# A change to a kernel

A Trainium2 kernel in raw Bass. Each change is traced through the code before it is run; then its result is given, and at the end why.

## The inputs

From the reference program:

~~~python
D_MODEL = 1024
BATCH = 1
SEQ = 256
DEPTH = 2
N_MIXERS = 2
N_RET_LAYERS = (DEPTH + 1) // 2
N_MLA_LAYERS = DEPTH // 2
ROPE_BASE = 10000.0
NORM_EPS = 1e-6
RET_HEADS = 4
RET_QK_DIM = D_MODEL // RET_HEADS
RET_V_DIM = 2 * RET_QK_DIM
RET_WIDTH = RET_HEADS * RET_V_DIM
RET_CHUNK = 128
MLA_HEADS = 16
MLA_NOPE = 128
MLA_ROPE = 64
MLA_V = 128
Q_LORA = 3 * D_MODEL // 4
KV_LORA = D_MODEL // 4
MLA_WIDTH = MLA_HEADS * MLA_V
Q_BLOCK = 128
PLE_DIM = 256
DEPTH_2 = 1
CONV_CH = D_MODEL // 2
CONV_K = 31
CONV_GROUPS = 8
POOL_CH = D_MODEL // 2
POOL_WINDOWS = (2, 4, 8, 16)
N_POOL_GROUPS = len(POOL_WINDOWS)
POOL_GROUP_CH = POOL_CH // N_POOL_GROUPS
POOL_GROUP_OUT = D_MODEL // N_POOL_GROUPS
N_BRANCH = 2
COL_A_VAL = CONV_CH
COL_A_GATE = 2 * CONV_CH
COL_POOL = 2 * CONV_CH + POOL_CH
COL_GATE_A = COL_POOL + D_MODEL
IN_COLS = COL_POOL + N_BRANCH * D_MODEL
D_FF = ((8 * D_MODEL // 3 + 127) // 128) * 128
FFN_K = 3
ALPHA = (2.0 * DEPTH_2) ** 0.25
LN_EPS = 1e-5
def setup_inputs(seed=0):
    out = dict(first_inputs(seed))
    for name, value in second_inputs(seed + 1).items():
        if name != "x":
            out[name + "_2"] = value
    return out
def setup_inputs(seed=0):
    import zlib
    import numpy as np
    out = dict(_drawn_inputs(seed))
    spreads = {}
    factors = {'post_norm_g': 2.781,
     'ret_gn_g': 3.234,
     'mla_q_norm_g': 5.723,
     'mla_kv_norm_g': 3.746,
     'b_ada_2': 8.0,
     'w_dw_a_2': 3.903,
     'b_dw_a_2': 8.0,
     'ln_a_g_2': 35.102,
     'ln_a_b_2': 64.0,
     'w_pw_a_2': 3.651,
     'pool_scale_2': 64.0,
     'ln1_b_2': 2.856,
     'b_dw_f_2': 27.409,
     'ln2_b_2': 2.832}
    for name, (base, spread) in spreads.items():
        noise = np.random.default_rng([zlib.crc32(name.encode()), seed]).standard_normal(out[name].shape)
        drawn = base * np.exp(spread * noise) if base else spread * noise
        out[name] = __import__('jax').numpy.asarray(drawn.astype(out[name].dtype))
    for name, factor in factors.items():
        out[name] = (out[name] * factor).astype(out[name].dtype)
    return out
~~~

## The kernel

This version passes the check below. Parts that the changes do not touch are left out, as marked.

~~~python
from contextlib import ExitStack
import numpy as np
import concourse.bass as bass
from concourse import mybir
F32 = mybir.dt.float32
F32R = mybir.dt.float32r
I32 = mybir.dt.int32
ALU = mybir.AluOpType
AX_X = mybir.AxisListType.X
ACT = mybir.ActivationFunctionType
P = 128
T = 256
D = 1024
# ... lines 14 to 16 left out
RET_HEADS, RET_V = 4, 512
# ... lines 18 to 21 left out
FF_TILES = 22
SCALE = (MLA_NOPE + MLA_ROPE) ** -0.5
ALPHA = 2.0 ** 0.25
RMS_EPS, LN_EPS = 1e-6, 1e-5
# ... lines 26 to 34 left out
NCOLS = _n
R_PRE0, R_POST0, R_PRE1, R_QKV, R_POST1, R_LN1G, R_LN1B, R_LN2G, R_LN2B = range(9)
B_HEAD = 0
B_RO = B_HEAD + 12 * RET_HEADS
B_PJ0 = B_RO + 16
B_PG0 = B_PJ0 + 2
B_MIN = B_PG0 + 8
B_MG = B_MIN + 10
B_GRP = B_MG + 4
B_MO = B_GRP + 44
B_PJ1 = B_MO + 16
B_PG1 = B_PJ1 + 2
B_WA = B_PG1 + 8
# ... lines 48 to 50 left out
B_PW = B_POOL + 1
B_WO = B_PW + 4
B_UP = B_WO + 8
B_DN = B_UP + 2 * FF_TILES
B_END = B_DN + FF_TILES
# ... lines 56 to 62 left out
V_KR = V_HEAD + 2 * RET_HEADS
V_WA = V_KR + 2
# ... lines 65 to 71 stand in the diff
ROUND = 1.5 * 2.0 ** 23
PI_IN = 3.1415925
def program(nc, x_in, p_in, pos_in, cols_in, rows_in, mask_in, tri_in, cnt_in, ident_in, ada_in, w, out):
    ctx = ExitStack()
    with ctx:
        def sb(name, shape, dt=F32):
            return ctx.enter_context(nc.sbuf_tensor(name, shape, dt))
        def sem(name):
            return ctx.enter_context(nc.semaphore(name))
        raw = sb("raw", [P, RING, 1024])
        whi = sb("whi", [P, RING, 1024], F32R)
        wlo = sb("wlo", [P, RING, 1024], F32R)
        ada_raw = sb("ada_raw", [P, 2, 1024])
        ada_acc = sb("ada_acc", [P, 2, 1024])
        X = sb("X", [P, 2, D])
        H = sb("H", [P, DT, 2, T], F32R)
        Y = sb("Y", [P, FF_TILES, 2, T], F32R)
        S = sb("S", [P, 4, 2, T], F32R)
# ... lines 90 to 92 left out
        Z = sb("Z", [P, DT, T])
        G = sb("G", [P, 16, T])
        praw = sb("praw", [P, 2, T])
        WK = sb("WK", [P, 20, T])
        TAB = sb("TAB", [P, 4, T])
        maskd = sb("maskd", [P, RET_HEADS, T])
        tri = sb("tri", [P, 3 * P])
        cnt = sb("cnt", [P, 4, 16])
        cols = sb("cols", [P, NCOLS])
        ident = sb("ident", [P, P])
        ones = sb("ones", [P, P])
        mod = sb("mod", [P, 48])
        siluc = sb("siluc", [P, 8])
        root = sb("root", [P, T])
        rstd = sb("rstd", [P, T])
# ... lines 108 to 116 stand in the diff
        mv = sb("mv", [P, 2, 2])
        def flat(a):
            return a.rearrange("p a t -> p (a t)")
        WT = flat(Z[:]).rearrange("p (t d) -> p t d", t=2)
        ROW_A, ROW_B, ROW_C, ROW_D = (flat(G[:, 4 * n:4 * n + 4, :]) for n in range(4))
# ... lines 122 to 139 left out
        U = WK[:, 5:10, :].rearrange("p a t -> p (a t)")[:, 0:4 * 272].rearrange("p (c n) -> p c n", c=4)
# ... lines 141 to 147 left out
        posi, posf = WK[:, 0, :].bitcast(I32), G[:, 12, :]
        rk, rt = WK[:, 16:18, :], WK[:, 4:6, :]
        mk, mt, mp = G[:, 8:10, :], G[:, 10:12, :], G[:, 14:16, :]
        PB = [ctx.enter_context(nc.psum_tensor(f"bank{i}", [P, 1024], F32)) for i in range(4)]
# ... lines 152 to 158 left out
        ada_used, mod_psum, mod_done = sem("ada_used"), sem("mod_psum"), sem("mod_done")
        ada_zero = sem("ada_zero")
        in_cols, in_pos, in_const, in_p = sem("in_cols"), sem("in_pos"), sem("in_const"), sem("in_p")
        in_x, in_x1, in_ident = sem("in_x"), sem("in_x1"), sem("in_ident")
        row_spread = sem("row_spread")
        row_a, row_b, row_c, row_d = sem("row_a"), sem("row_b"), sem("row_c"), sem("row_d")
        const_ready = sem("const_ready")
        trig_step, trig_arg, trig_ready = sem("trig_step"), sem("trig_arg"), sem("trig_ready")
        silu_c, mla_arg, mla_step = sem("silu_c"), sem("mla_arg"), sem("mla_step")
# ... lines 168 to 174 stand in the diff
        ln1_done, final = sem("ln1_done"), sem("final")
        rope_tmp, rope_ready = sem("rope_tmp"), sem("rope_ready")
# ... lines 177 to 180 left out
        ph_ready, p_ready, rope_read, mod_one, ci_pad = (sem("ph_ready"), sem("p_ready"), sem("rope_read"), sem("mod_one"),
                                                        sem("ci_pad"))
        sig_ready, x_ready = sem("sig_ready"), sem("x_ready")
# ... lines 184 to 197 left out
        def col(name, t=0, n=1):
            return cols[:, COLS[name] + t:COLS[name] + t + n]
        def dcol(name, t):
            return cols[:, bass.ds(t + COLS[name], 1)] if not isinstance(t, int) else col(name, t)
# ... lines 202 to 205 left out
        def tok(t):
            return slice(P * t, P * t + P)
        def quad(b, q):
            return b[:, 512 * q:512 * q + 512].rearrange("p (k m) -> p k m", k=4)
        def over(a, n):
            return a.unsqueeze(1).to_broadcast([P, n, T])
# ... lines 212 to 214 left out
        def finish(sp):
            for t in range(2):
                for h in range(2):
                    c = slice(512 * h, 512 * h + 512)
                    sp.wait_ge(final, 2 * t + h + 1)
                    sp.dma_start(out[:, t, c], X[:, t, c]).then_inc(stored, 16)
            sp.wait_ge(stored, 16 * 4)
        @block.sync
        def _(sp):
            def load(base, src, n, per=0, i=0):
                s = base % RING
                sp.wait_ge(lo_done, base + 1 + per * i)
                sp.dma_start(raw[:, s, 0:n], src).then_inc(raw_loaded[s], 16)
            def load_loop(base, name, count, per, first=0):
                blocks, n = w[name], w[name].shape[2]
                with sp.Fori(0, count) as i:
                    for j in range(per):
                        load(base + j, blocks[bass.ds(per * i + first + j, 1)].rearrange("b p n -> p (b n)"), n, per, i)
            def load_some(base, name, j0, j1):
                blocks, n = w[name], w[name].shape[2]
                for j in range(j0, j1):
                    load(base + j, blocks[j], n)
            def load_all(base, name):
                load_some(base, name, 0, w[name].shape[0])
            def load_row(dst, r, loaded):
# ... lines 240 to 246 stand in the diff
            sp.wait_ge(trig_ready, 2)
            load_row(ROW_A, R_POST0, row_a)
            load_row(ROW_B, R_PRE1, row_b)
            load_row(ROW_C, R_QKV, row_c)
            load_some(B_RO, "ret_out", 12, 16)
            load_all(B_PJ0, "proj0")
            load_loop(B_PG0, "ple_gate0", 2, 4)
            sp.wait_ge(p_ready, 1)
            sp.dma_start(praw[:], p_in[1]).then_inc(in_p, 16)
# ... lines 256 to 269 left out
            with sp.Fori(0, 3) as i:
                load_group(0, i, True)
            load_group(3, 0, False)
            load_some(B_MO, "mla_out", 0, 8)
            sp.wait_ge(mo_gated, MLA_HEADS + 1)
            load_row(ROW_A, R_POST1, row_a)
            load_some(B_MO, "mla_out", 8, 16)
            load_all(B_PJ1, "proj1")
            load_loop(B_PG1, "ple_gate1", 2, 4)
# ... lines 279 to 284 left out
            sp.wait_ge(merged_t, 4)
# ... lines 286 to 294 left out
        def _(pe):
# ... lines 296 to 414 left out
            pe.wait_ge(row_a, 16)
# ... lines 416 to 418 left out
            last.then_inc(row_spread, 1)
# ... lines 420 to 422 left out
            with pe.Fori(0, RET_HEADS) as i:
                for j in range(4):
                    if j % 2 == 0:
                        b = free_d(V_HEAD + j // 2, 2, i)
                    strip(B_HEAD + j, halves(b)[j % 2], H, 12, i, h_waits(U_PRE0) if j == 0 else ())
# ... lines 428 to 473 left out
            pe.wait_ge(mod_done, 1)
# ... lines 475 to 479 left out
            token_pass(B_MIN, 0, 0, H, 0, 4, tile_waits(U_PRE1, 0))
            turn_tile(U_PRE1, 1, WT, PB[1])
            mod_columns(2, 1, M1)
            token_pass(B_MIN, 1, 0, H, 0, 4, tile_waits(U_PRE1, 1))
            pe.wait_ge(mod_done, 2)
# ... lines 485 to 589 left out
            pe.wait_ge(mod_done, 3)
# ... lines 591 to 597 left out
            pe.wait_ge(mod_done, 3)
            mod_row(2, PB[3])
            pe.wait_ge(mod_done, 4)
# ... lines 601 to 634 left out
            both_tokens(B_WO, 0, H, 4, 4, [(merged_lo, j + 1) for j in range(4)])
            token_pass(B_WO, 0, 1, H, 0, 4)
            token_pass(B_WO, 1, 1, H, 0, 4)
            turn_tile(U_LNB, 0, WT, PB[2])
            turn_tile(U_LNB, 1, WT, PB[3])
            strips_a(B_UP, A_UP, 11, U_LNB)
            both_tokens(B_DN, 0, Y, 11, 11, [(fl_ready, j + 1) for j in range(11)])
            both_tokens(B_DN, 1, Y, 11, 7)
            token_pass(B_DN, 0, 1, Y, 7, 11)
            token_pass(B_DN, 1, 1, Y, 7, 11)
        @block.scalar
        def _(act):
            activation = nc.scalar.activation
            def split(base, n=1024, per=0, i=0):
                b = base + AHEAD
                if b >= B_END:
                    return
                s = b % RING
                act.wait_ge(raw_loaded[s], 16 * (b // RING) + 16 + 16 * (per // RING) * i)
                act.wait_ge(pe_done, b + 1 + per * i)
                activation(whi[:, s, 0:n], raw[:, s, 0:n], ACT.Copy).then_inc(hi_done, 1)
# ... lines 656 to 662 left out
            tables = [0]
# ... lines 664 to 671 stand in the diff
                    o = (H[:, 4 * q + k:4 * q + k + n, 0, tok(t)] if dst is None else dst[k])
                    op = activation(o, quad(b, q)[:, k:k + n, :], ACT.Copy)
                op.then_inc(turn_hi, 1)
            def shift_quad(u, t, b, gain, offset):
                zt = WT[:, t, :].rearrange("p (k m) -> p k m", k=8)
                act.wait_ge(turned_psum, 2 * (u + t) + 1)
                for k in range(4):
                    op = activation(zt[:, k, :], b[:, P * k:P * k + P], ACT.Identity, bias=mod[:, offset + k:offset + k + 1],
                                    scale=mod[:, gain + k:gain + k + 1])
# ... lines 681 to 683 left out
            def shifted_hi(u, t):
                zt = WT[:, t, :].rearrange("p (k m) -> p k m", k=8)
                act.wait_ge(shifted_d, u - U_LNA + t + 1)
# ... lines 687 to 714 stand in the diff
                split(bj + 1)
                split(bg)
                for q in range(2):
                    hi_quad(u, 1, q, PB[3])
# ... lines 719 to 733 stand in the diff
                act.wait_ge(in_p, 16 * layer + 16)
                activation(Sh[:, 0:2, :], praw[:], ACT.Copy).then_inc(ph_ready, 1)
# ... lines 736 to 762 stand in the diff
                for j in range(12):
                    split(B_HEAD + j, 1024, 12, i)
                    if j in (0, 5):
                        load_ada(0 if j == 0 else 2, 4, i)
                    if j == 8:
                        used(B_HEAD + 7, 12, i)
                        activation(V[:, 0, :], M0, ACT.Copy).then_inc(v_ready, 1)
                        activation(V[:, 1, :], M1, ACT.Copy).then_inc(v_ready, 1)
                    if j == 10:
                        evac(B_HEAD + 9, 0, SG[:, 0:2, :], ACT.Silu, 12, i)
# ... lines 773 to 775 left out
                    if j == 11:
                        act.wait_ge(gstat, i + 1)
                        activation(root[:], M1[:, 0:T], ACT.Sqrt, bias=col("rms_eps"), scale=1.0 / RET_V).then_inc(groot, 1)
                evac(B_HEAD + 11, 1, SG[:, 2:4, :], ACT.Silu, 12, i)
                act.wait_ge(yf_ready, i + 1)
# ... lines 781 to 790 stand in the diff
            def qkv_squares(t):
                square_sum(PB[2 + t][:, 0:768], WT[:, t, 0:768], ssq[:, t, 0:1])
                square_sum(PB[2 + t][:, 768:1024], WT[:, t, 768:1024], ssq[:, t, 1:2])
            def qkv_hi(t):
                hi_quad(U_QKV, t, 0, PB[2 + t], dst={0: Y[:, 16:20, 0, tok(t)]})
                hi_quad(U_QKV, t, 1, PB[2 + t], ((0, 2), (2, 2)),
# ... lines 797 to 816 left out
            def group(o, i, gates):
# ... lines 818 to 820 left out
                def exps(h):
                    act.wait_ge(s_bias, at(h + 1, 4))
                    s = h % 2
                    activation(SM[:, s, 0:P], SM[:, s, 0:P], ACT.Exp, bias=small[:, s, 2:3], scale=SCALE,
                               accum_out=small[:, s, 4:5]).then_inc(s_exp, 1)
                    activation(SM[:, s, P:P + T], SM[:, s, P:P + T], ACT.Exp, bias=small[:, s, 3:4], scale=SCALE,
# ... lines 827 to 867 left out
                activation(dyn(Yh, 4 * i + 4 * o, 4), YG, ACT.Copy).then_inc(yh_ready, 1)
# ... lines 869 to 876 stand in the diff
            shift_quad(U_LNA, 1, PB[1], 8, 0)
            shifted_hi(U_LNA, 1)
            for n, (o, b) in enumerate(((ROW_G1, PB[3]), (ROW_G2, PB[2]))):
# ... lines 880 to 893 left out
            def tap(k, i=0, per=0):
                if per or k > 5:
                    act.wait_ge(conv_sum, k - 5 + per * i)
                activation(DG[:, k % 6, :], ident[:], ACT.Copy, scale=dcol("dwa", CONV_K * 3 + k + per * i))\
# ... lines 898 to 914 left out
            activation(CO[:, 3, :], M1[:, 0:T], ACT.Identity, bias=col("bdwa", 3)).then_inc(conv_last, 1)
# ... lines 916 to 921 left out
            table(ACT.Sqrt)
            act.wait_ge(stat_ready, 1)
            activation(root[:], M3[:, 0:T], ACT.Sqrt, bias=col("ln_eps"), scale=1.0 / (4 * P)).then_inc(root_done, 1)
            for t in range(4):
                if t % 2 == 0:
                    act.wait_ge(t_ready, t // 2 + 1)
                activation(Z[:, t, :], Z[:, t, :], ACT.Silu, bias=col("lnab", t), scale=col("lnag", t)).then_inc(act_conv, 1)
# ... lines 929 to 931 left out
            for j in range(5):
                if j < 4:
                    split(B_PW + j)
# ... lines 935 to 943 stand in the diff
            split(B_WO + 7)
# ... lines 945 to 953 left out
            def up_pass(o, i):
                def conv_start(f):
                    used(B_UP + 4 * o + 2 * f + 1, 4, i)
                    for n in range(2):
                        x = 4 * i + 4 * o + 2 * f + n
                        activation(CV[:, 2 * f + n, :], GA[f][:, T * n:T * n + T], ACT.Identity,
                                   bias=dcol("bdwf", x), scale=dcol("dwf", x + 2 * 44)).then_inc(cv0, 1)
# ... lines 961 to 974 left out
            with act.Fori(0, 10) as i:
# ... lines 976 to 983 stand in the diff
            stt = nc.vector.scalar_tensor_tensor
            ts = nc.vector.tensor_scalar
            def split(base, n=1024, per=0, i=0):
                b = base + AHEAD
                if b >= B_END:
                    return
                s = b % RING
                dve.wait_ge(hi_done, b + 1 + per * i)
                tt(wlo[:, s, 0:n], raw[:, s, 0:n], f32(whi[:, s, 0:n]), ALU.subtract).then_inc(lo_done, 1)
            def used(base, per=0, i=0):
# ... lines 994 to 1009 stand in the diff
                dve.wait_ge(rope_tmp, tmp_n + per[0] * i)
                dve.wait_ge(free_sem, free_n + per[1] * i)
                tt(dst[:, 0, :], ta[:, 0, :], tb[:, 1, :], ALU.subtract).then_inc(ready, 1)
                tt(dst[:, 1, :], tb[:, 0, :], ta[:, 1, :], ALU.add).then_inc(ready, 1)
                dve.wait_ge(ready, ready_n + per[2] * i)
            steps = [0]
            def step(op):
                steps[0] += 1
                op.then_inc(dve_step, 1)
# ... lines 1019 to 1029 stand in the diff
                dve.wait_ge(turn_hi, 2 * (u + t) + q + 1)
                for k, n in parts:
# ... lines 1032 to 1035 left out
            def lo_tile(u, t, b):
                for q in range(2):
                    lo_quad(u, t, q, b)
            def update(n, h, t, x0):
                dve.wait_ge(sig_ready, x0 + n + 1)
                c = slice(512 * h, 512 * h + 512)
                step(tt(SGT[:, n % 2, :], SGT[:, n % 2, :], PB[t][:, c], ALU.mult))
                tt(X[:, t, c], X[:, t, c], SGT[:, n % 2, :], ALU.add).then_inc(x_ready, 1)
            def half_stats(t, h):
# ... lines 1045 to 1055 stand in the diff
                dve.wait_ge(turned_psum, 2 * (u + t) + 2)
                for k in range(4, 8):
                    op = ts(zt[:, k, :], b[:, P * k:P * k + P], mod[:, gain + k:gain + k + 1],
                            mod[:, offset + k:offset + k + 1], ALU.mult, ALU.add)
                op.then_inc(shifted_d, 1)
            def shifted_lo(u, t):
                zt = WT[:, t, :].rearrange("p (k m) -> p k m", k=8)
                for q in range(2):
                    c = slice(4 * q, 4 * q + 4)
                    dve.wait_ge(turn_hi, 2 * (u + t) + q + 1)
                    tt(H[:, c, 1, tok(t)], zt[:, c, :], f32(H[:, c, 0, tok(t)]), ALU.subtract).then_inc(turn_lo, 1)
            def residual_half(t, h, row):
                c = slice(512 * h, 512 * h + 512)
                step(tt(WT[:, t, c], PB[2 + t][:, c], row[:, c], ALU.mult))
                step(stt(X[:, t, c], X[:, t, c], ALPHA, WT[:, t, c], ALU.mult, ALU.add))
                half_stats(t, h)
            def out_rows(base, ada0, n_root, row, loaded):
                for j in range(13):
                    split(base + j)
                    if j % 4 == 1:
                        ada(ada0 + j // 2, 0, 0, 0, 0, j // 4)
                    if j % 4 == 2:
                        ada(ada0 + j // 2, 1, 0, 0, 0, j // 4)
                    if j == 12:
                        ada(ada0 + 6, 0, 0, 0, 0, 3)
                dve.wait_ge(row_a, loaded)
                post_rows(n_root, 0, row)
                split(base + 13)
                split(base + 14)
# ... lines 1085 to 1108 stand in the diff
            nc.vector.memset(prime[:, 0:1], 0.0).then_inc(pe_done, RING)
            nc.vector.memset(prime[:, 1:2], 0.0).then_inc(lo_done, RING)
            nc.vector.memset(prime[:, 2:3], 0.0).then_inc(act_free, 2)
            nc.vector.memset(prime[:, 3:4], 0.0).then_inc(dve_free, 2)
            nc.vector.memset(prime[:, 4:5], 0.0).then_inc(ada_used, 2)
# ... lines 1114 to 1122 stand in the diff
            def chained(op):
                trig[0] += 1
                op.then_inc(trig_step, 1)
                dve.wait_ge(trig_step, trig[0])
            chained(nc.vector.tensor_copy(posf, posi))
# ... lines 1128 to 1141 stand in the diff
                chained(stt(rt, rk, -c, rt, ALU.mult, ALU.add))
            chained(ts(rt[:, 0, :], rt[:, 0, :], float(np.float32(np.pi / 2)), None, ALU.add))
            ts(rt, rt, PI_IN, -PI_IN, ALU.min, ALU.max).then_inc(trig_arg, 1)
# ... lines 1145 to 1148 left out
            with dve.Fori(0, RET_HEADS) as i:
                def gated(t, b):
                    return stt(YF[:, t, :], b[:, T * (t % 2):T * (t % 2) + T], dcol("gn", 4 * i + t), SG[:, t, :],
                               ALU.mult, ALU.mult)
                for j in range(12):
                    split(B_HEAD + j, 1024, 12, i)
                    if j == 2:
                        used(B_HEAD + 1, 12, i)
                        rope(GD[0], TA, TB, 0, Q, 1, dve_free, V_HEAD + 3, rope_ready, 2, (2, 2, 4), i)
                    if j == 4:
                        used(B_HEAD + 3, 12, i)
# ... lines 1160 to 1182 left out
                nc.vector.reciprocal(rstd[:], root[:]).then_inc(grs, 1)
                dve.wait_ge(grs, i + 1)
                dve.wait_ge(o_free, i + 2)
                tt(YF, YF, over(rstd[:], 4), ALU.mult).then_inc(yf_ready, 1)
# ... lines 1187 to 1210 stand in the diff
            def qkv_lo(t):
# ... lines 1212 to 1233 left out
            def group(o, i, gates):
# ... lines 1235 to 1237 left out
                def masked(h):
# ... lines 1239 to 1242 left out
                    tt(SM[:, s, :], GD[s][:, 0:P + T], tri[:], ALU.add).then_inc(s_masked, 1)
# ... lines 1244 to 1248 left out
                def normed(h):
                    dve.wait_ge(s_exp, at(2 * h + 2, 8))
                    s = h % 2
                    nc.vector.reciprocal(small[:, s, 6:8], small[:, s, 4:6]).then_inc(s_inv, 1)
# ... lines 1253 to 1303 left out
            with dve.Fori(0, 3) as i:
# ... lines 1305 to 1327 stand in the diff
            dve.wait_ge(ci_pad, 1)
            with dve.Fori(0, 2) as i:
                def gated_value(f, i):
                    dve.wait_ge(sgt_ready, 2 * i + f + 1)
                    tt(CI[:, bass.ds(2 * i + f, 1), 30:30 + T], GD[f][:, 0:T].unsqueeze(1), SGT[:, f:f + 1, 0:T],
# ... lines 1333 to 1339 left out
            def taps(k, i=0, per=0):
                for c in range(3):
                    x = CI[:, c, bass.ds(k + per * i, T)]
                    w_tap = dcol("dwa", CONV_K * c + k + per * i)
                    if per == 0 and k == 0:
                        ts(CO[:, c, :], x, w_tap, col("bdwa", c), ALU.mult, ALU.add).then_inc(conv_step, 1)
                    else:
                        dve.wait_ge(conv_step, 3 * k + c - 2 + 3 * per * i)
                        stt(CO[:, c, :], x, w_tap, CO[:, c, :], ALU.mult, ALU.add).then_inc(conv_step, 1)
# ... lines 1349 to 1372 left out
            for p in range(2):
                stt(pair(Z, p), over(M2[:, 0:T], 2), -1.0 / (4 * P), pair(CO, p), ALU.mult, ALU.add).then_inc(centred, 1)
# ... lines 1375 to 1377 left out
            nc.vector.reciprocal(rstd[:], root[:]).then_inc(rstd_ready, 1)
# ... lines 1379 to 1386 left out
            for j in range(6):
                if j < 4:
                    split(B_PW + j)
                if 1 <= j < 5:
# ... lines 1391 to 1394 left out
                    tt(pair(Z, p), pair(Z, p), pair(G, 4 + p), ALU.add).then_inc(merged_t, 1)
# ... lines 1396 to 1399 left out
            for j in range(5):
                split(B_WO + j)
            used(B_WO + 3)
            dve.wait_ge(g_ready, 2)
            residual_half(0, 0, ROW_G1)
# ... lines 1405 to 1411 stand in the diff
                half_stats(t, 1)
                variance(t)
            dve.wait_ge(tok_done, K_WO + 1)
# ... lines 1415 to 1429 stand in the diff
            split(B_WO + 7)
# ... lines 1431 to 1439 left out
            def up_pass(o, i):
                def older_taps(f):
                    for k in (1, 0):
                        for n in range(2):
# ... lines 1444 to 1450 left out
                            stt(CV[:, c, :], UPAD[:, c, k:k + T], dcol("dwf", 4 * i + 4 * o + c + 44 * k), CV[:, c, :],
                                ALU.mult, ALU.add).then_inc(cv_step, 1)
# ... lines 1453 to 1467 left out
            for j in range(2, 13):
                split(B_DN + j)
            used(B_DN + 10)
            residual_half(0, 0, ROW_G2)
            for j in range(13, 16):
                split(B_DN + j)
            residual_half(1, 0, ROW_G2)
            for j in range(16, 19):
# ... lines 1476 to 1482 stand in the diff
                    stt(X[:, t, c], X[:, t, c], rs[:, t, 0:1], ROW_D[:, c], ALU.mult, ALU.add).then_inc(final, 1)
            dve.wait_ge(tok_done, K_DN + 1)
# ... lines 1485 to 1494 stand in the diff
            def chained(op):
                step[0] += 1
                op.then_inc(pool_step, 1)
                pool.wait_ge(pool_step, step[0])
            def angle(op):
                step[0] += 1
                op.then_inc(mla_step, 1)
                pool.wait_ge(mla_step, step[0])
            gts, gtt = nc.gpsimd.tensor_scalar, nc.gpsimd.tensor_tensor
            pows = [0]
            def row_step(op):
                pows[0] += 1
                op.then_inc(pow_step, 1)
# ... lines 1508 to 1517 stand in the diff
                row_step(gts(ve[:, t, 0:1], ve[:, t, 0:1], 1.0 / D, RMS_EPS, ALU.mult, ALU.add))
                row_root_of(t)
            def root_of_latents(n, t):
                pool.wait_ge(row_sq, n)
                row_step(gts(ve[:, t, 0:1], ssq[:, t, 0:1], 1.0 / (Q_TILES * P), RMS_EPS, ALU.mult, ALU.add))
                row_step(gts(ve[:, t, 1:2], ssq[:, t, 1:2], 1.0 / (KV_TILES * P), RMS_EPS, ALU.mult, ALU.add))
                row_root_of(t, 2)
            def root_of_variance(n, t, eps):
# ... lines 1526 to 1536 stand in the diff
            angle(gts(mk[:, 1, :], mt[:, 1, :], 1.0 / TWO_PI, None, ALU.mult))
            angle(gts(mk, mk, ROUND, None, ALU.add))
            angle(gts(mk, mk, ROUND, None, ALU.subtract))
            for c in TURN:
                angle(gts(mp, mk, -c, None, ALU.mult))
                angle(gtt(mt, mt, mp, ALU.add))
# ... lines 1543 to 1558 stand in the diff
            pool.wait_ge(act_free, A_WP + 2 + 2)
            for g, window in enumerate(WINDOWS):
                src, shift, n = U[:, g, :], 1, 0
                while shift < window:
                    lo = 2 * shift - 1
                    dst = W1[:, n % 2, :]
                    chained(gtt(dst[:, lo:16 + T], src[:, lo:16 + T], src[:, lo - shift:16 + T - shift], ALU.add))
                    src, shift, n = dst, 2 * shift, n + 1
                chained(gtt(src[:, 16:32], src[:, 16:32], cnt[:, g, :], ALU.mult))
# ... lines 1568 to 1575 stand in the diff
    return a.reshape(a.shape[0] // P, P, a.shape[1] // P, P)
# ... lines 1577 to 1588 left out
def kernel(x, p, positions, pre_norm_g, post_norm_g, ret_w_in, ret_gn_g, ret_w_out, mla_w_in, mla_q_norm_g,
# ... lines 1590 to 1643 left out
    cols = cat([_col(ret_gn_g[0]), _col(b_ada_2[0]), _col(c_2[0]), dwa, _col(b_dw_a_2[0]), _col(ln_a_g_2[0]),
# ... lines 1645 to 1661 left out
~~~

## The check

Each version is built for the chip and then run in the instruction-level simulator with its race detector on. The run must end, and the outputs must be finite and agree with the reference within bounds. A version can fail by a data race, a semaphore race, a deadlock, NaN or inf, wrong values, a read of memory that it has not written, or a refusal by the build. The simulator fills memory that was never written with NaN and refuses most reads of bytes that still belong to an earlier tile. The race detector takes semaphore waits and drains, with what follows from them, as order. Queue order serves between TensorE's matmuls and transposes, except in the row-tile case below; on another engine it does not order a compute instruction's write after an earlier compute instruction's read, whatever the distance. It also counts as data races, when nothing orders them, two engines on one PSUM bank and 32-partition quadrant, reads included; two matmuls from different row tiles of one tiling mode into one bank and quadrant; and two Pool instructions in which different Q7 cores both read or both write the same 16 partitions, the cores being counted from each operand's start partition. A wait on an engine's compute instruction covers its earlier compute instructions. Most reads of SBUF or PSUM bytes last written under another tensor's name are refused, padding included.

## Change 1, to the kernel above

~~~diff
--- before.py
+++ after.py
@@ -65,7 +65,6 @@
 V_POOL = V_WA + 4
 V_PW = V_POOL + 4
 U_PRE0, U_PLE0, U_PRE1, U_QKV, U_PLE1, U_LNA, U_LNB = 0, 2, 4, 6, 8, 10, 12
-N_PRE0, N_POST0, N_PRE1, N_QKV, N_POST1, N_LNA, N_LN1, N_LNB, N_LN2 = 0, 2, 4, 6, 8, 10, 12, 14, 16
 K_RO, K_PG0, K_MIN, K_MO, K_PG1, K_WO, K_DN = 0, 1, 3, 5, 6, 8, 9
 X_PLE0, X_PLE1 = 0, 4
 TURN = (6.28125, float(np.float32(0.0019350051879882812)), 2.0 * np.pi - 6.28125 - 0.0019350051879882812)
@@ -108,9 +107,12 @@
         SGT = sb("SGT", [P, 2, 512])
         small = sb("small", [P, 2, 8])
         prime = sb("prime", [P, 8])
-        warm = sb("warm", [P, 4])
+        warm = sb("warm", [P, 16])
         ssq = sb("ssq", [P, 2, 2])
         ve = sb("ve", [P, 2, 2])
+        rts = sb("rts", [P, 2, 2])
+        pb = sb("pb", [P, 2])
+        eps = sb("eps", [P, 2])
         mhalf = sb("mhalf", [P, 2])
         rs = sb("rs", [P, 2, 2])
         bst = sb("bst", [P, 2, 12])
@@ -168,7 +170,7 @@
         sq_ready, stat_ready, root_done, rstd_ready = sem("sq_ready"), sem("stat_ready"), sem("root_done"), sem("rstd_ready")
         mean_psum, centred, t_ready = sem("mean_psum"), sem("centred"), sem("t_ready")
         tok_done, row_sq, row_root, row_var = sem("tok_done"), sem("row_sq"), sem("row_root"), sem("row_var")
-        pow_step = sem("pow_step")
+        pow_step, act_root, ssq_half = sem("pow_step"), sem("act_root"), sem("ssq_half")
         dve_step, wt_ready, turned_psum, turn_hi, turn_lo = (sem("dve_step"), sem("wt_ready"), sem("turned_psum"),
                                                               sem("turn_hi"), sem("turn_lo"))
         shifted_a, shifted_d, g_psum, g_ready = sem("shifted_a"), sem("shifted_d"), sem("g_psum"), sem("g_ready")
@@ -240,7 +242,10 @@
                 sp.dma_start(dst, rows_in[r].partition_broadcast(P)).then_inc(loaded, 16)
             sp.dma_start(X[:, 0, :], x_in[:, 0, :]).then_inc(in_x, 16)
             sp.dma_start(X[:, 1, :], x_in[:, 1, :]).then_inc(in_x1, 16)
-            load_some(B_HEAD, "head", 0, 12)
+            load_some(B_HEAD, "head", 0, 2)
+            sp.dma_start(cols[:], cols_in).then_inc(in_cols, 16)
+            sp.dma_start(posi, pos_in.partition_broadcast(P)).then_inc(in_pos, 16)
+            load_some(B_HEAD, "head", 2, 12)
             load_loop(B_HEAD + 12, "head", RET_HEADS - 1, 12, 12)
             load_some(B_RO, "ret_out", 0, 12)
             sp.wait_ge(y_ready, RET_HEADS)
@@ -664,8 +669,22 @@
             def table(func):
                 activation(warm[:, tables[0]:tables[0] + 1], ones[:, 0:1], func)
                 tables[0] += 1
+            sums = [0]
             def square_sum(src, o, total):
+                sums[0] += 1
                 activation(o, src, ACT.Square, accum_out=total).then_inc(row_sq, 1)
+            def row_root_of(t, src, size, offset):
+                activation(rts[:, t, 0:1], src, ACT.Sqrt, bias=offset, scale=1.0 / size).then_inc(act_root, 1)
+            def first_half(t):
+                act.wait_ge(row_sq, sums[0])
+                activation(pb[:, t:t + 1], ssq[:, t, 0:1], ACT.Identity, bias=eps[:, 0:1], scale=1.0 / D).then_inc(ssq_half, 1)
+            def root_of_halves(n, t):
+                act.wait_ge(row_sq, sums[0])
+                act.wait_ge(ssq_half, n)
+                row_root_of(t, ssq[:, t, 1:2], D, pb[:, t:t + 1])
+            def var_root(n, t):
+                act.wait_ge(row_var, n)
+                row_root_of(t, mv[:, t, 1:2], 1, eps[:, 1:2])
             def hi_quad(u, t, q, b, parts=((0, 4),), dst=None):
                 act.wait_ge(turned_psum, 2 * (u + t) + q + 1)
                 for k, n in parts:
@@ -687,28 +706,38 @@
                 activation(H[:, 4:8, 0, tok(t)], zt[:, 4:8, :], ACT.Copy).then_inc(turn_hi, 1)
             def dyn(a, t, n):
                 return a[:, bass.ds(t, n), :]
-            def out_rows(base, k, ada0):
+            def out_rows(base, k, ada0, n):
                 def square_half(t, h):
                     c = slice(512 * h, 512 * h + 512)
                     square_sum(PB[2 + t][:, c], WT[:, t, c], ssq[:, t, h:h + 1])
                 for j in range(16):
+                    if j == 6:
+                        table(ACT.Sqrt)
                     if j == 10:
                         used(base + 7)
                         square_half(0, 0)
+                        first_half(0)
                         square_half(1, 0)
+                        first_half(1)
                     if j == 13:
                         act.wait_ge(tok_done, k + 1)
                         square_half(0, 1)
+                        root_of_halves(n + 1, 0)
                     split(base + j)
                     if j % 4 == 0:
                         load_ada(ada0 + j // 2, 0, 0)
                 used(base + 15)
                 square_half(1, 1)
+                root_of_halves(n + 2, 1)
             def sigmoid(n, h, t, x0):
                 if n >= 2:
                     act.wait_ge(x_ready, x0 + n - 1)
                 activation(SGT[:, n % 2, :], PB[2 + t][:, 512 * h:512 * h + 512], ACT.Sigmoid).then_inc(sig_ready, 1)
-            def gate_evac(bj, bg, u, k, x0):
+            def square_x(t, h, x):
+                act.wait_ge(x_ready, x)
+                c = slice(512 * h, 512 * h + 512)
+                square_sum(X[:, t, c], WT[:, t, c], ssq[:, t, h:h + 1])
+            def gate_evac(bj, bg, u, k, x0, squares):
                 split(bj)
                 for q in range(2):
                     hi_quad(u, 0, q, PB[2])
@@ -719,15 +748,23 @@
                 table(ACT.Sigmoid)
                 act.wait_ge(tok_done, k + 1)
                 sigmoid(0, 0, 0, x0)
-                for j in range(1, 4):
-                    split(bg + j)
+                split(bg + 1)
+                if squares:
+                    square_x(0, 0, x0 + 1)
+                split(bg + 2)
+                split(bg + 3)
                 used(bg + 3)
                 sigmoid(1, 0, 1, x0)
                 split(bg + 4)
+                if squares:
+                    square_x(1, 0, x0 + 2)
                 act.wait_ge(tok_done, k + 2)
                 sigmoid(2, 1, 0, x0)
-                for j in range(5, 8):
-                    split(bg + j)
+                split(bg + 5)
+                if squares:
+                    square_x(0, 1, x0 + 3)
+                split(bg + 6)
+                split(bg + 7)
                 used(bg + 7)
                 sigmoid(3, 1, 1, x0)
             def p_hi(layer):
@@ -736,27 +773,30 @@
             def evac(base, f, dst, func, per=0, i=0):
                 used(base, per, i)
                 activation(dst, wide(GA[f % 2]), func).then_inc(act_free, 1)
-            act.dma_start(cols[:], cols_in).then_inc(in_cols, 16)
-            act.dma_start(posi, pos_in.partition_broadcast(P)).then_inc(in_pos, 16)
+            act.dma_start(ROW_A[0:1, :], rows_in[R_PRE0].unsqueeze(0)).then_inc(row_a, 16)
             act.dma_start(ident[:], ident_in).then_inc(in_ident, 16)
-            act.dma_start(ROW_A[0:1, :], rows_in[R_PRE0].unsqueeze(0)).then_inc(row_a, 16)
             act.wait_ge(const_ready, 1)
+            table(ACT.Sqrt)
             for t in range(2):
                 act.wait_ge((in_x, in_x1)[t], 16)
                 square_sum(X[:, t, :], WT[:, t, :], ssq[:, t, 0:1])
+                act.wait_ge(row_sq, t + 1)
+                row_root_of(t, ssq[:, t, 0:1], D, eps[:, 0:1])
             act.dma_start(maskd[:], mask_in).then_inc(in_const, 16)
             act.dma_start(tri[:], tri_in).then_inc(in_const, 16)
             act.dma_start(cnt[:], cnt_in).then_inc(in_const, 16)
             act.dma_start(praw[:], p_in[0]).then_inc(in_p, 16)
+            for q in range(2):
+                hi_quad(U_PRE0, 0, q, PB[2])
             split(-3)
-            for t in range(2):
-                for q in range(2):
-                    hi_quad(U_PRE0, t, q, PB[2 + t])
+            for q in range(2):
+                hi_quad(U_PRE0, 1, q, PB[3])
             split(-2)
             split(-1)
             p_hi(0)
             act.wait_ge(in_cols, 16)
             activation(siluc[:], col("c", 0, 8), ACT.Silu).then_inc(silu_c, 1)
+            table(ACT.Sin)
             act.wait_ge(trig_arg, 1)
             activation(TAB[:, 0:2, :], rt, ACT.Sin).then_inc(trig_ready, 1)
             with act.Fori(0, RET_HEADS) as i:
@@ -781,10 +821,11 @@
                 activation(dyn(Yh, 4 * i, 4), YF, ACT.Copy).then_inc(yh_ready, 1)
             act.wait_ge(mla_arg, 1)
             activation(TAB[:, 2:4, :], mt, ACT.Sin).then_inc(trig_ready, 1)
-            out_rows(B_RO, K_RO, 16)
-            gate_evac(B_PJ0, B_PG0, U_PLE0, K_PG0, X_PLE0)
+            out_rows(B_RO, K_RO, 16, 0)
+            gate_evac(B_PJ0, B_PG0, U_PLE0, K_PG0, X_PLE0, True)
             for q in range(2):
                 hi_quad(U_PRE1, 0, q, PB[0])
+            square_x(1, 1, X_PLE0 + 4)
             split(B_MIN)
             for q in range(2):
                 hi_quad(U_PRE1, 1, q, PB[1])
@@ -869,8 +910,8 @@
             with act.Fori(0, 3) as i:
                 group(0, i, True)
             group(3, 0, False)
-            out_rows(B_MO, K_MO, 40)
-            gate_evac(B_PJ1, B_PG1, U_PLE1, K_PG1, X_PLE1)
+            out_rows(B_MO, K_MO, 40, 2)
+            gate_evac(B_PJ1, B_PG1, U_PLE1, K_PG1, X_PLE1, False)
             act.wait_ge(mod_one, 2)
             shift_quad(U_LNA, 0, PB[0], 8, 0)
             shifted_hi(U_LNA, 0)
@@ -935,9 +976,16 @@
                 if j > 0:
                     act.wait_ge(merged_t, j)
                     activation(pair(Hh, j - 1), pair(Z, j - 1), ACT.Copy).then_inc(merged_hi, 1)
-            for j in range(7):
+            for j in range(5):
                 split(B_WO + j)
+            table(ACT.Sqrt)
+            var_root(3, 0)
+            split(B_WO + 5)
+            var_root(4, 0)
+            split(B_WO + 6)
+            var_root(5, 1)
             shift_quad(U_LNB, 0, PB[2], 32, 24)
+            var_root(6, 1)
             shifted_hi(U_LNB, 0)
             shift_quad(U_LNB, 1, PB[3], 32, 24)
             shifted_hi(U_LNB, 1)
@@ -976,8 +1024,13 @@
                 up_pass(1, i)
             gelu(11)
             hidden_hi(11, FF_TILES - 2)
-            for j in range(2, 19):
+            for j in range(2, 15):
                 split(B_DN + j)
+            table(ACT.Sqrt)
+            for j in range(15, 19):
+                split(B_DN + j)
+            var_root(7, 0)
+            var_root(8, 1)
         @block.vector
         def _(dve):
             tt = nc.vector.tensor_tensor
@@ -994,16 +1047,16 @@
                 dve.wait_ge(pe_done, base + RING + 1 + per * i)
             def dyn(a, t, n):
                 return a[:, bass.ds(t, n), :]
+            zeros = [1]
             def ada(x, n, a, per, i, o=0):
                 dve.wait_ge(ada_loaded[n], 16 * (x // 2) + 16 + 16 * (per // 2) * i)
                 dve.wait_ge(ada_used, x + 2 + per * i)
+                dve.wait_ge(ada_zero, zeros[0])
                 stt(ada_acc[:, a, :], ada_raw[:, n, :], siluc[:, bass.ds(2 * i + 2 * o + n, 1)], ada_acc[:, a, :],
                     ALU.mult, ALU.add).then_inc(ada_used, 1)
             def mod_read(call, g, n, b):
                 dve.wait_ge(mod_psum, call + 1)
                 tt(mod[:, 8 * g:8 * (g + n)], b[:, 0:8 * n], col("bada", 8 * g, 8 * n), ALU.add).then_inc(mod_done, 1)
-                nc.vector.memset(ada_acc[:], 0.0).then_inc(ada_zero, 1)
-                dve.wait_ge(ada_zero, call + 2)
             def rope(b, ta, tb, cos, dst, tmp_n, free_sem, free_n, ready, ready_n, per=(0, 0, 0), i=0, frees=1):
                 tt(ta, wide(b), over(TAB[:, cos, :], 2), ALU.mult).then_inc(rope_tmp, 1)
                 tt(tb, wide(b), over(TAB[:, cos + 1, :], 2), ALU.mult).then_inc(free_sem, frees)
@@ -1019,11 +1072,13 @@
                 dve.wait_ge(dve_step, steps[0])
             def root_of(n):
                 dve.wait_ge(row_root, n)
-            def pre_rows(n, t, row):
-                root_of(n)
+            def inverse_of(n, t):
+                dve.wait_ge(act_root, n)
+                step(nc.vector.reciprocal(rs[:, t, 0:1], rts[:, t, 0:1]))
+            def pre_rows(t, row):
                 stt(WT[:, t, :], X[:, t, :], rs[:, t, 0:1], row, ALU.mult, ALU.mult).then_inc(wt_ready, 1)
             def post_rows(n, t, row):
-                root_of(n)
+                inverse_of(n, t)
                 step(stt(WT[:, t, :], PB[2 + t][:], rs[:, t, 0:1], row, ALU.mult, ALU.mult))
                 tt(X[:, t, :], X[:, t, :], WT[:, t, :], ALU.add).then_inc(wt_ready, 1)
             def lo_quad(u, t, q, b, parts=((0, 4),), hi=None, lo=None):
@@ -1045,11 +1100,11 @@
                 step(nc.vector.bn_stats(bst[:, t, 6 * h:6 * h + 6], X[:, t, 512 * h:512 * h + 512]))
             def variance(t):
                 nc.vector.bn_aggr(mv[:, t, :], bst[:, t, :]).then_inc(row_var, 1)
-            def mean_square(t):
-                step(nc.vector.bn_aggr(mv[:, t, :], bst[:, t, :]))
-                stt(mv[:, t, 1:2], mv[:, t, 0:1], mv[:, t, 0:1], mv[:, t, 1:2], ALU.mult, ALU.add).then_inc(row_var, 1)
-            def centred_rows(n, t):
-                root_of(n)
+            def centred_rows(n, t, on_act=False):
+                if on_act:
+                    inverse_of(n, t)
+                else:
+                    root_of(n)
                 ts(WT[:, t, :], X[:, t, :], mv[:, t, 0:1], rs[:, t, 0:1], ALU.subtract, ALU.mult).then_inc(wt_ready, 1)
             def shift_quad(u, t, b, gain, offset):
                 zt = WT[:, t, :].rearrange("p (k m) -> p k m", k=8)
@@ -1085,24 +1140,29 @@
                 ada(ada0 + 7, 1, 0, 0, 0, 3)
                 split(base + 15)
                 post_rows(n_root + 1, 1, row)
-            def gate_start(bj, bg, u, x0):
+            def gate_start(bj, bg, u, x0, stats):
                 split(bj)
                 lo_tile(u, 0, PB[2])
                 split(bj + 1)
                 split(bg)
                 lo_tile(u, 1, PB[3])
                 update(0, 0, 0, x0)
-                dve.wait_ge(x_ready, x0 + 1)
-                half_stats(0, 0)
+                if stats:
+                    dve.wait_ge(x_ready, x0 + 1)
+                    half_stats(0, 0)
                 for j in range(1, 4):
                     split(bg + j)
                 update(1, 0, 1, x0)
-                dve.wait_ge(x_ready, x0 + 2)
-                half_stats(1, 0)
+                if stats:
+                    dve.wait_ge(x_ready, x0 + 2)
+                    half_stats(1, 0)
                 split(bg + 4)
                 update(2, 1, 0, x0)
-                dve.wait_ge(x_ready, x0 + 3)
-                half_stats(0, 1)
+                if stats:
+                    dve.wait_ge(x_ready, x0 + 3)
+                    half_stats(0, 1)
+                    variance(0)
+                split(bg + 5)
             def p_lo(layer):
                 dve.wait_ge(ph_ready, layer + 1)
                 tt(S[:, 0:2, 1, :], praw[:], f32(S[:, 0:2, 0, :]), ALU.subtract).then_inc(p_ready, 1)
@@ -1114,9 +1174,20 @@
             nc.vector.memset(prime[:, 5:6], 0.0).then_inc(o_free, 1)
             nc.vector.memset(prime[:, 6:7], 0.0).then_inc(groot, 1)
             nc.vector.memset(prime[:, 7:8], 0.0).then_inc(mo_gated, 1)
+            nc.vector.memset(eps[:, 0:1], RMS_EPS)
+            nc.vector.memset(eps[:, 1:2], LN_EPS)
             nc.vector.memset(ones[:], 1.0).then_inc(const_ready, 1)
             nc.vector.memset(ada_acc[:], 0.0).then_inc(ada_zero, 1)
             dve.wait_ge(ada_zero, 1)
+            dve.wait_ge(row_spread, 1)
+            for t in range(2):
+                inverse_of(t + 1, t)
+                pre_rows(t, PB[0][:])
+            lo_tile(U_PRE0, 0, PB[2])
+            split(-3)
+            lo_tile(U_PRE0, 1, PB[3])
+            split(-2)
+            split(-1)
             dve.wait_ge(in_cols, 16)
             dve.wait_ge(in_pos, 16)
             trig = [0]
@@ -1128,14 +1199,6 @@
             chained(ts(rt, over(posf, 2), col("invf_ret"), None, ALU.mult))
             chained(ts(rk[:, 0, :], rt[:, 0, :], 1.0 / TWO_PI, 0.25, ALU.mult, ALU.add))
             chained(ts(rk[:, 1, :], rt[:, 1, :], 1.0 / TWO_PI, None, ALU.mult))
-            dve.wait_ge(row_spread, 1)
-            pre_rows(1, 0, PB[0][:])
-            pre_rows(2, 1, PB[0][:])
-            split(-3)
-            lo_tile(U_PRE0, 0, PB[2])
-            lo_tile(U_PRE0, 1, PB[3])
-            split(-2)
-            split(-1)
             chained(ts(rk, rk, ROUND, None, ALU.add))
             chained(ts(rk, rk, ROUND, None, ALU.subtract))
             for c in TURN:
@@ -1187,24 +1250,24 @@
                 dve.wait_ge(yh_ready, i + 1)
                 tt(dyn(Yl, 4 * i, 4), YF, f32(dyn(Yh, 4 * i, 4)), ALU.subtract).then_inc(y_ready, 1)
             mod_read(0, 0, 2, GD[1])
-            out_rows(B_RO, 16, N_POST0 + 1, ROW_A, 32)
-            gate_start(B_PJ0, B_PG0, U_PLE0, X_PLE0)
-            mean_square(0)
+            zeros[0] = 2
+            out_rows(B_RO, 16, 3, ROW_A, 32)
+            gate_start(B_PJ0, B_PG0, U_PLE0, X_PLE0, False)
             dve.wait_ge(row_b, 16)
-            pre_rows(N_PRE1 + 1, 0, ROW_B)
-            for j in range(5, 8):
-                split(B_PG0 + j)
+            root_of(1)
+            pre_rows(0, ROW_B)
+            split(B_PG0 + 6)
+            lo_tile(U_PRE1, 0, PB[0])
             update(3, 1, 1, X_PLE0)
-            dve.wait_ge(x_ready, X_PLE0 + 4)
-            half_stats(1, 1)
-            mean_square(1)
-            lo_tile(U_PRE1, 0, PB[0])
-            pre_rows(N_PRE1 + 2, 1, ROW_B)
+            split(B_PG0 + 7)
+            root_of(2)
+            pre_rows(1, ROW_B)
             split(B_MIN)
             lo_tile(U_PRE1, 1, PB[1])
             mod_read(1, 2, 1, M1)
+            zeros[0] = 3
             def qkv_rows(t):
-                root_of(N_QKV + t + 1)
+                root_of(t + 3)
                 stt(WT[:, t, 0:768], PB[2 + t][:, 0:768], rs[:, t, 0:1], ROW_C[:, 0:768], ALU.mult, ALU.mult)
                 stt(WT[:, t, 768:1024], PB[2 + t][:, 768:1024], rs[:, t, 1:2], ROW_C[:, 768:1024], ALU.mult, ALU.mult)\
                     .then_inc(wt_ready, 1)
@@ -1305,23 +1368,23 @@
                 group(0, i, True)
             group(3, 0, False)
             mod_read(2, 3, 2, GD[1])
+            zeros[0] = 4
             for g in (1, 4):
                 ts(mod[:, 8 * g:8 * g + 8], mod[:, 8 * g:8 * g + 8], 1.0, None, ALU.add).then_inc(mod_one, 1)
-            out_rows(B_MO, 40, N_POST1 + 1, ROW_A, 48)
-            gate_start(B_PJ1, B_PG1, U_PLE1, X_PLE1)
-            variance(0)
-            centred_rows(N_LNA + 1, 0)
-            for j in range(5, 8):
-                split(B_PG1 + j)
+            out_rows(B_MO, 40, 5, ROW_A, 48)
+            gate_start(B_PJ1, B_PG1, U_PLE1, X_PLE1, True)
+            centred_rows(5, 0)
             update(3, 1, 1, X_PLE1)
             dve.wait_ge(x_ready, X_PLE1 + 4)
             half_stats(1, 1)
             variance(1)
             dve.wait_ge(mod_one, 2)
             shift_quad(U_LNA, 0, PB[0], 8, 0)
-            centred_rows(N_LNA + 2, 1)
+            centred_rows(6, 1)
             mod_read(3, 5, 1, M0)
             shifted_lo(U_LNA, 0)
+            split(B_PG1 + 6)
+            split(B_PG1 + 7)
             shift_quad(U_LNA, 1, PB[1], 8, 0)
             shifted_lo(U_LNA, 1)
             nc.vector.memset(CI[:, :, 0:30], 0.0).then_inc(ci_pad, 1)
@@ -1405,7 +1468,7 @@
             residual_half(1, 0, ROW_G1)
             def first_norm(n, t):
                 variance(t)
-                root_of(n)
+                inverse_of(n, t)
                 step(stt(X[:, t, :], X[:, t, :], mv[:, t, 0:1], ROW_A, ALU.subtract, ALU.mult))
                 step(stt(X[:, t, :], X[:, t, :], rs[:, t, 0:1], ROW_B, ALU.mult, ALU.add))
                 half_stats(t, 0)
@@ -1415,15 +1478,15 @@
             residual_half(0, 1, ROW_G1)
             dve.wait_ge(row_a, 64)
             dve.wait_ge(row_b, 32)
-            first_norm(N_LN1 + 1, 0)
+            first_norm(7, 0)
             split(B_WO + 5)
-            centred_rows(N_LN1 + 2, 0)
+            centred_rows(8, 0, True)
             split(B_WO + 6)
             used(B_WO + 7)
             residual_half(1, 1, ROW_G1)
-            first_norm(N_LN1 + 3, 1)
+            first_norm(9, 1)
             shift_quad(U_LNB, 0, PB[2], 32, 24)
-            centred_rows(N_LN1 + 4, 1)
+            centred_rows(10, 1, True)
             shifted_lo(U_LNB, 0)
             shift_quad(U_LNB, 1, PB[3], 32, 24)
             shifted_lo(U_LNB, 1)
@@ -1476,7 +1539,7 @@
                 split(B_DN + j)
             def last_norm(n, t):
                 variance(t)
-                root_of(n)
+                inverse_of(n, t)
                 for h in range(2):
                     c = slice(512 * h, 512 * h + 512)
                     step(stt(X[:, t, c], X[:, t, c], mv[:, t, 0:1], ROW_C[:, c], ALU.subtract, ALU.mult))
@@ -1485,10 +1548,10 @@
             residual_half(0, 1, ROW_G2)
             dve.wait_ge(row_c, 32)
             dve.wait_ge(row_d, 16)
-            last_norm(N_LN2 + 1, 0)
+            last_norm(11, 0)
             used(B_DN + 21)
             residual_half(1, 1, ROW_G2)
-            last_norm(N_LN2 + 2, 1)
+            last_norm(12, 1)
         @block.gpsimd
         def _(pool):
             step = [0]
@@ -1508,10 +1571,6 @@
                 pool.wait_ge(pow_step, pows[0])
             def row_root_of(t, n=1):
                 gtt(rs[:, t, 0:n], ve[:, t, 0:n], mhalf[:, 0:n], ALU.pow).then_inc(row_root, 1)
-            def root_of_sum(n, t):
-                pool.wait_ge(row_sq, n)
-                row_step(gts(ve[:, t, 0:1], ssq[:, t, 0:1], 1.0 / D, RMS_EPS, ALU.mult, ALU.add))
-                row_root_of(t)
             def root_of_halves(n, t):
                 pool.wait_ge(row_sq, n)
                 row_step(gtt(ve[:, t, 0:1], ssq[:, t, 0:1], ssq[:, t, 1:2], ALU.add))
@@ -1526,11 +1585,12 @@
                 pool.wait_ge(row_var, n)
                 row_step(gts(ve[:, t, 0:1], mv[:, t, 1:2], eps, None, ALU.add))
                 row_root_of(t)
+            def clear_sums(n):
+                pool.wait_ge(mod_done, n)
+                nc.gpsimd.memset(ada_acc[:], 0.0).then_inc(ada_zero, 1)
             row_step(nc.gpsimd.memset(mhalf[:], -0.5))
-            for t in range(2):
-                root_of_sum(t + 1, t)
             pool.wait_ge(in_cols, 16)
-            pool.wait_ge(trig_step, 1)
+            pool.wait_ge(trig_arg, 1)
             for n in range(2):
                 angle(gts(mt[:, n, :], posf, col("invf_mla"), None, ALU.mult))
             angle(gts(mk[:, 0, :], mt[:, 0, :], 1.0 / TWO_PI, 0.25, ALU.mult, ALU.add))
@@ -1543,16 +1603,15 @@
             angle(gts(mt[:, 0, :], mt[:, 0, :], float(np.float32(np.pi / 2)), None, ALU.add))
             gts(mt, mt, PI_IN, -PI_IN, ALU.min, ALU.max).then_inc(mla_arg, 1)
             step[0] = 0
-            root_of_halves(5, 0)
-            root_of_halves(6, 1)
-            root_of_variance(1, 0, RMS_EPS)
-            root_of_variance(2, 1, RMS_EPS)
-            root_of_latents(8, 0)
-            root_of_latents(10, 1)
-            root_of_halves(13, 0)
-            root_of_halves(14, 1)
-            root_of_variance(3, 0, LN_EPS)
-            root_of_variance(4, 1, LN_EPS)
+            clear_sums(1)
+            root_of_halves(9, 0)
+            root_of_halves(10, 1)
+            clear_sums(2)
+            root_of_latents(12, 0)
+            root_of_latents(14, 1)
+            clear_sums(3)
+            root_of_variance(1, 0, LN_EPS)
+            root_of_variance(2, 1, LN_EPS)
             pool.wait_ge(dve_free, V_WA + 3)
             nc.gpsimd.memset(U[:, :, 0:16], 0.0).then_inc(pads, 1)
             pool.wait_ge(pads, 1)
@@ -1568,8 +1627,6 @@
                 chained(gts(src[:, 16:16 + T], src[:, 16:16 + T], 1.0 / window, None, ALU.mult))
                 gtt(PO[:, g, :], src[:, 16:16 + T], U[:, g, 16:16 + T], ALU.subtract).then_inc(pooled, 1)
                 pool.wait_ge(pooled, g + 1)
-            for n, t in enumerate((0, 0, 1, 1, 0, 1)):
-                root_of_variance(n + 5, t, LN_EPS)
 def _features(a):
     return np.ascontiguousarray(a.T.reshape(-1, P, a.shape[0]).transpose(1, 0, 2))
 def _tiles(a):
~~~

### Trace

1. Diff in order.
- `N_*` constants go.
- `warm` grows to 16 columns; `rts`, `pb`, `eps` are new (SBUF, 80 bytes per partition in all).
- Semaphores `act_root`, `ssq_half` are new.
- SP now loads `cols` and `posi`, after head blocks 0 and 1.
- ACT gains `row_root_of`, `first_half`, `root_of_halves`, `var_root`, `square_x`; `out_rows` uses `first_half` and `root_of_halves`, and `gate_evac` uses `square_x`.
- ACT start: Sqrt table, roots, reordered `hi_quad(U_PRE0)`.
- ACT at B_WO: `var_root` between splits; at B_DN: `var_root` after the splits.
- DVE: `ada` waits `ada_zero`; `mod_read` loses its memset; `inverse_of` replaces many `root_of`; `mean_square` goes.
- DVE start, gate phases and norms are reordered or renumbered.
- Pool: `root_of_sum` goes, `clear_sums` arrives, waits are renumbered, the last variance loop goes.

2. Does the moved memset of `ada_acc` race? `clear_sums(n)` waits `mod_done` n. That increment is on the DVE add that follows `dve.wait_ge(mod_psum, call + 1)`, so PE's reads of `ada_acc` precede the memset. The next `ada` waits `ada_zero` at `zeros[0]`: 1 in the head loop, 2 for x=16..23, 3 in the groups, 4 for x=40..47. Increments are DVE 1, then Pool 2, 3, 4. Each Pool increment follows a `mod_read` that follows an `ada` which waited the previous value, so no two increments compete. After `mod_read(3)` no `ada` remains: `mod` has 48 columns and x ends at 47.

3. Could `clear_sums` stall Pool into a cycle? Pool's order is clear 1, halves 9 and 10, clear 2, latents 12 and 14, clear 3, variances 1 and 2. DVE's order is `mod_read(0)`, out_rows, root 1 and 2, `mod_read(1)`, qkv roots 3 and 4, groups, `mod_read(2)`, out_rows, roots 5 and 6. The two agree item for item.

4. Count `row_sq`: start 1, 2; `out_rows` gives (0,0)=3, (1,0)=4, (0,1)=5, (1,1)=6; `square_x` gives (0,0)=7, (1,0)=8, (0,1)=9, (1,1)=10; qkv 11 to 14; MO 15 to 18. `root_of_halves(9, 0)` has both halves of t=0, `root_of_halves(10, 1)` those of t=1; latents at 12 and 14 match. The `sums[0]` values on ACT follow the same count.

5. `row_root`: Pool makes 1, 2 (halves), 3, 4 (latents), 5, 6 (variance). DVE waits 1, 2, `t + 3`, 5, 6. `act_root`: start 1, 2; RO 3, 4; MO 5, 6; WO 7 to 10; DN 11, 12. DVE's `inverse_of` takes exactly these. `ssq_half` runs 1, 2 then 3, 4, matching `n + 1` and `n + 2` with n=0 and 2. `row_var`: `variance` gives 1, 2 for Pool, 3 to 6 and 7, 8 for `var_root`; `mean_square` no longer adds to it.

6. Are the new buffers written before use? `eps` is set by two DVE memsets ahead of the `ones` memset that increments `const_ready`; ACT waits `const_ready`, and that wait covers earlier DVE instructions. `pb` is written by `first_half` and read after `ssq_half`. `rts` is read after `act_root`. `table` writes `warm`: the old four columns held its calls, and six are added, so 16 suffice.

7. Reuse hazards. `ssq[:, t, 0]` is read by `first_half` and next written by `square_x`; ACT waited `ssq_half` between. `ssq[:, t, 1]` is read by the root, whose `act_root` gates DVE and then `x_ready`, which `square_x` waits. `rts[:, 0]` at root 8 is overwritten after `row_var` 4, which DVE raises after the stepped reciprocal 7. `mv` at the second `variance(0)` follows `inverse_of(7)`, so ACT's read is done. `rs` is rewritten only after `step` waits or a round trip.

8. `square_x` uses `WT[:, t, c]` as scratch. Its earlier reader, the add in `post_rows`, precedes `update` and so `x_ready`. The next writer, `pre_rows(0, ROW_B)`, waits `root_of(1)`, which needs `row_sq` 9. Tile 1 is covered by `root_of(2)` and `row_sq` 10. That same chain orders DVE's writes of X before `pre_rows` reads X, replacing the removed `x_ready` waits. PE's turn of `U_PLE0` is in omitted lines; `post_rows` signals X as its product.

9. Deadlock in gate 0? `split(-3)` must make block 0, so AHEAD is 3. ACT: sigmoid 0, split bg+1, `square_x` needing update 0; DVE reaches update 0 after split bg. ACT split bg+4 makes block bg+7, and DVE does its half after update 1, before update 2. DVE then waits root 1, fed by `square_x(0, 1)`, which needs update 2 only. `lo_tile(U_PRE1, 0)` needs ACT past sigmoid 3, which needs block bg+7 used, already split. Then update 3 supplies `square_x(1, 1)`; both engines issue split B_MIN (block B_MIN+3) before waiting on the turn of tile 1. PE's token pass of tile 0 therefore gets its four blocks. The chain ends.

10. Gate 1: DVE delays splits B_PG1+6 and +7 past `mod_read(3)` and `shifted_lo(U_LNA, 0)`. Block bg+7 is ready, and the next strips need both U_LNA tiles, so no printed line needs blocks B_WA+1 or +2 earlier. PE lines 591 to 597 are omitted.

11. WO: `var_root(3, 0)` follows ACT split B_WO+4, which makes block B_WO+7, all that `tok_done` K_WO+1 needs. DVE raises `row_var` 3, gets root 7, raises 4, then waits split +5, which ACT issues right after root 7. Root 9 comes after split +6 on both. Root 10 comes after ACT's `shift_quad(U_LNB, 0)`, which needs only `centred_rows(8, ...)`. ACT reads PB[2] columns 0:512 and DVE 512:1024, separate banks. DN: all useful splits precede `var_root(7, 0)`.

12. Start: DVE now does rows before `in_cols`. It waits `row_spread`, roots 1 and 2, then tile 0, split -3, tile 1; ACT goes tile 0, split -3, tile 1. SP's DMAs of `cols` and `posi` need no wait. Pool's wait on `trig_arg` covers the `posf` copy; `mla_arg` still precedes `trig_ready` 2 and so the reload of G.

13. Operands: Sqrt and Identity with [P,1] bias are already used forms (the Trainium skill on ScalarE: bias may be a per-partition operand). Arithmetic holds: pb = s0/D + eps, then sqrt(s1/D + pb), then the reciprocal. The skill gives Sqrt a measured error of 58 ULP, small here; simulator precision is not printed.

14. Forecast: the riskiest access is ACT's scratch write into `WT` during the gate, closed by `act.wait_ge(x_ready, x)` on one side and `root_of` on the other. No fault emerges; what remains is omitted PE code. The version is expected to pass.

Verdict before the run: it passes the check (chance of passing: 80 in 100).

### Result

The version failed with a data race.

~~~text
RaceCondition: Single-core race (core 0)
READ(mod) without proper synchronization with prior op WRITE(mod) which is DVE instruction #465, but this READ is only synchronized with DVE instructions through #463.
Prior Instruction I-6077 : DVE TensorTensor wait:S[mod_psum]>=3 out=[dt.float32@mod_set+24:[[48, 128], [1, 16]]] in=[dt.float32@bank1_set+512:[[1024, 128], [1, 16]], dt.float32@cols_set+40:[[396, 128], [1, 16]]] op=AluOpType.add  update:S[mod_done]++1
Current Instruction I-6079 : DVE TensorScalarPtr out=[dt.float32@mod_set+32:[[48, 128], [1, 8]]] in=[dt.float32@mod_set+32:[[48, 128], [1, 8]], 1] op0=AluOpType.add reverse0=False op1=AluOpType.bypass reverse1=False apply_transpose=False is_tensor_scalar_addr=False is_scalar_tensor_tensor=False is_tensor_tensor_scan=False negate_second_output=False  update:S[mod_one]++1
~~~

## Trying a fix

The message names two DVE instructions. I-6077, DVE #465, is the add of `mod_read(2, 3, 2, GD[1])`: it waits `mod_psum` 3, writes 16 columns of `mod` from 24, and increments `mod_done`. I-6079 reads columns 32 to 39, the `g = 4` pass of the `mod_one` loop, while ordered only through #463. DVE queue order does not complete the add before that read. Earlier, `mod_read` ended with a memset and `dve.wait_ge(ada_zero, call + 2)`; that wait on a later DVE instruction also covered the add. The change removed both lines, and trace step 2 followed only `ada_acc`. A wait for `mod_done` 3 is needed: calls 0, 1 and 2 raise it to 3. Placed before the loop, it covers both groups. The other printed DVE reads of `mod`, in `shift_quad`, come after `mod_one` 2.

~~~diff
--- before.py
+++ after.py
@@ -1370,4 +1370,5 @@
             mod_read(2, 3, 2, GD[1])
             zeros[0] = 4
+            dve.wait_ge(mod_done, 3)
             for g in (1, 4):
                 ts(mod[:, 8 * g:8 * g + 8], mod[:, 8 * g:8 * g + 8], 1.0, None, ALU.add).then_inc(mod_one, 1)
~~~

The wait holds DVE until the add that raises `mod_done` to 3 has completed, so both in-place additions read finished columns. It cannot block, since that add is already issued, and `mod_read(3)` makes the fourth increment only later. No memset returns to DVE, so the clearing stays on Pool. The risk is a second fault behind this one, in the gates, the norms or omitted PE lines, where the removed wait also ordered earlier DVE work; none shows in the printed code. Chance of passing: 82 in 100.

The patched version passed the check.

The patched version passed, so the check is satisfied with this one wait; it was not run on a chip. The patch cures the fault: the wait counts the add's own `mod_done` increment. It gives up only the overlap of the `g = 1` pass with that add, since columns 8 to 15 do not depend on it. The clearing of `ada_acc` stays on Pool. The printed code shows no other place to mend.

## Why change 1 failed

The rule is the check's: semaphore waits and drains, with what follows from them, give order, while, as the message shows, DVE queue order alone does not order a read after an earlier write. Before the change the loop had no wait of its own; it was protected from inside `mod_read`. `zeros[0] = 4` is Python only, and the next wait on `ada_zero` is in `ada`, after the loop.

On a chip, the Trainium skill on VectorE says a same-engine read-after-write needs a semaphore and can read stale data. It also reports that one intervening DVE op removed the stale reads in its measurements, and the g=1 trip intervenes here. Harm is therefore unsettled; not run.

The trace in hindsight. What step 2 says of `ada_acc` holds, but it stopped short. It asked only whether the moved memset races on `ada_acc`, and it followed `ada_zero` to the next `ada`. It left open what else the removed `dve.wait_ge(ada_zero, call + 2)` had ordered. Step 1 had already reduced that removal to "`mod_read` loses its memset" and dropped the wait.

No step visited `for g in (1, 4)`, though it is printed in the hunk after `zeros[0] = 4`. Setting the slice of its second trip beside the slice that `mod_read(2, 3, 2, ...)` writes, with no wait printed between, would have shown the race.

Step 14 named the `WT` scratch write as the riskiest access. That write is closed as step 8 said, but it was the wrong place. Its "No fault emerges" is false, and so is the forecast built on it: the race lies in printed DVE code, not in the omitted PE code. The counts in steps 4 and 5 stand on recount.

To carry over. When a change moves or removes a wait, list every earlier instruction that the wait covered. For each, find what now orders the next access that conflicts with it, a read or a write, on the same engine or another.
